# A change to a kernel

A Trainium2 kernel in raw Bass. Each change is traced through the code before it is run; then its result is given, and at the end why.

## The inputs

From the reference program:

~~~python
D_MODEL = 1024
BATCH = 1
SEQ = 512
DEPTH = 1
PLE_DIM = 256
EPS = 1e-6
GLA_HEADS = 4
GLA_DK = D_MODEL // 2 // GLA_HEADS
GLA_DV = D_MODEL // GLA_HEADS
GLA_RANK = 16
GLA_TAU = 16.0
GLA_CHUNK = 64
GLA_QK_W = GLA_HEADS * GLA_DK
GLA_V_W = GLA_HEADS * GLA_DV
ATT_GROUPS = ((128, 1), (512, 4), (2048, 16))
ATT_HEADS_PER_GROUP = 4
ATT_HEAD_DIM = 128
N_ATT_GROUPS = len(ATT_GROUPS)
N_ATT_HEADS = N_ATT_GROUPS * ATT_HEADS_PER_GROUP
ATT_W = ATT_HEADS_PER_GROUP * ATT_HEAD_DIM
ATT_BLOCK = 128
REL_BUCKETS = 32
REL_MAX_DIST = 2048
D_FF = 4 * D_MODEL
NEG_INF = -1e30
SPLIT_SIZES = (GLA_QK_W, GLA_QK_W, GLA_V_W, GLA_V_W, GLA_RANK,
               N_ATT_GROUPS * 3 * ATT_W, 2 * D_MODEL)
IN_COLS = sum(SPLIT_SIZES)
DEPTH_2 = 2
CHUNK = 64
A_HEADS = 4
A_WIDTH = D_MODEL
A_HEAD_DIM = A_WIDTH // A_HEADS
CONV_WIDTH = 4
B_HEADS = 8
B_WIDTH = D_MODEL
B_HEAD_DIM = B_WIDTH // B_HEADS
SB_BLOCK = 128
POOL_WINDOWS = (2, 4, 8, 16)
C_GROUPS = len(POOL_WINDOWS)
def setup_inputs(seed=0):
    out = dict(first_inputs(seed))
    for name, value in second_inputs(seed + 1).items():
        if name != "x":
            out[name + "_2"] = value
    return out
def setup_inputs(seed=0):
    import zlib
    import numpy as np
    out = dict(_drawn_inputs(seed))
    spreads = {}
    factors = {'ln1': 2.82,
     'b_a': 2.754,
     'gla_gn': 5.937,
     'ln3': 200.0,
     'post_norm_g_2': 2.889,
     'bias_i_2': 64.0,
     'head_norm_g_2': 4.201,
     'ln2': 7.067,
     'p': 3.075,
     'w_pp': 3.098,
     'w_pg': 4.45}
    for name, (base, spread) in spreads.items():
        noise = np.random.default_rng([zlib.crc32(name.encode()), seed]).standard_normal(out[name].shape)
        drawn = base * np.exp(spread * noise) if base else spread * noise
        out[name] = __import__('jax').numpy.asarray(drawn.astype(out[name].dtype))
    for name, factor in factors.items():
        out[name] = (out[name] * factor).astype(out[name].dtype)
    return out
~~~

## The kernel

This version passes the check below. Parts that the changes do not touch are left out, as marked.

~~~python
from contextlib import ExitStack
import numpy as np
import concourse.bass as bass
from concourse import mybir
F32 = mybir.dt.float32
F32R = mybir.dt.float32r
U32 = mybir.dt.uint32
ACT = mybir.ActivationFunctionType
ALU = mybir.AluOpType
AX = mybir.AxisListType.X
P = 128
SEQ = 512
MT = SEQ // P
D = 1024
KD = D // P
NCOL = 512
# ... lines 17 to 23 left out
REL_BUCKETS, REL_MAX_DIST = 32, 2048
D_FF, PLE = 4 * D, 256
LSTM_HEADS, LSTM_HD, CONV = 4, 256, 4
LO_AT = 32
SB_HEADS = 8
POOL_WINDOWS = (2, 4, 8, 16)
# ... lines 30 to 33 left out
KEYS = (2 * P, P, P)
# ... lines 35 to 37 left out
    half = REL_BUCKETS // 2
# ... lines 39 to 59 left out
def plan_slabs(W):
    slabs = []
    def slab(name, w, col, row=0, rows=D, banks=MT):
# ... lines 63 to 109 left out
    for at, name in enumerate(("lstm_k", "lstm_v")):
# ... lines 111 to 113 left out
    for at, name in enumerate(("lstm_o", "lstm_z")):
        for i in range(2):
            slab(name, w_ab, (3 + at) * D + i * NCOL)
    for half in range(2):
        for at, name in enumerate(("sb_q", "sb_k", "sb_v")):
# ... lines 119 to 128 left out
    def pool_mix(g):
# ... lines 130 to 139 left out
    first = bank0 = used0 = 0
    filled = [0] * 4
    for at, s in enumerate(slabs):
        s.at, s.first, s.bank0, s.used0, s.end = at, first, bank0, used0, bank0 + s.banks
# ... lines 144 to 152 left out
def two_blocks(nc, W, out):
    slabs = plan_slabs(W)
    by_name = {}
# ... lines 156 to 160 left out
    with ctx:
        def sb(name, shape, dt=F32):
            return ctx.enter_context(nc.sbuf_tensor(name, shape, dt))
        def sem(name):
            return ctx.enter_context(nc.semaphore(name))
# ... lines 166 to 185 left out
        cols = sb("cols", [P, 140])
# ... lines 187 to 189 left out
        rstd = sb("rstd", [P, 16])
        scale = sb("scale", [P, MT])
# ... lines 192 to 198 left out
        lstm_den = sb("lstm_den", [P, 16])
        lstm_m = sb("lstm_m", [LSTM_HEADS, MT + 1])
# ... lines 201 to 205 left out
        def view(at, *shape):
            n = int(np.prod(shape))
            assert at + n <= ARENA, (at, shape)
            v = arena[:, at:at + n]
            names = "abc"[:len(shape)]
            if len(shape) == 1:
                return v
            return v.rearrange(f"p ({' '.join(names)}) -> p {' '.join(names)}", **{c: k for c, k in zip(names, shape)})
# ... lines 214 to 229 left out
        ln1_row, ln2_row, pre1_row = view(8192, D), view(20480, D), view(4096, D)
# ... lines 231 to 248 left out
        lstm_q, lstm_k = view(0, KD, SEQ), view(4096, KD, SEQ)
        conv_raw = view(8192, 4, SEQ)
        lstm_v, k_wa = view(8192, MT, LSTM_HEADS * (LSTM_HD + 1)), view(12304, MT, D)
        lstm_c = view(16400, 2 * LSTM_HEADS, LSTM_HD + 1)
# ... lines 253 to 259 stand in the diff
        if_rows = view(16400 + 8 * SEQ, SEQ)[0:2 * LSTM_HEADS, :]
        lstm_reset = view(21008, SEQ)
        lstm_h, gate_tmp = view(4096, MT, D), view(17408, 2, SEQ)
        sb_q, sb_k = [view(8192, 4, SEQ), view(4096, 4, SEQ)], [view(10240, 4, SEQ), view(6144, 4, SEQ)]
        sb_v, sb_o = [view(12288, MT, SEQ), view(14336, MT, SEQ)], view(0, MT, D)
        sb_l, sb_at = view(16384, 2, SEQ), view(17408, 2, SEQ)
        sb_gate = view(12288, MT, SEQ)
        y, y_gain = view(8192, MT, D), view(0, MT, D)
        post_row = [view(16384, D), view(17408, D)]
        odd_z = view(0, 16, SEQ)
# ... lines 270 to 272 left out
        LN3, GN, HN, BA, PS, CONV_AT = 0, 8, 16, 24, 28, 44
# ... lines 274 to 278 left out
        proj_full, proj_free = sem("proj_full"), sem("proj_free")
# ... lines 280 to 293 left out
        x_final, x_half = sem("x_final"), sem("x_half")
# ... lines 295 to 310 left out
        lstm_if_copied, lstm_f_moved = sem("lstm_if_copied"), sem("lstm_f_moved")
        lstm_f_ready, lstm_l1 = sem("lstm_f_ready"), sem("lstm_l1")
# ... lines 313 to 319 stand in the diff
        lstm_gated, ya_ready = sem("lstm_gated"), sem("ya_ready")
# ... lines 321 to 323 left out
        pre1_loaded = sem("pre1_loaded")
# ... lines 325 to 339 left out
        ALL = slice(0, MT)
        def tile(m):
            return slice(m, m + 1)
# ... lines 343 to 371 left out
        LOOP_SLABS = slabs[first_up.at:first_up.at + 6]
# ... lines 373 to 444 left out
            def step(ins):
                steps[0] += 1
                ins.then_inc(pool_step, 1)
                pool.wait_ge(pool_step, steps[0])
# ... lines 449 to 479 left out
        def _(act):
            steps = [0]
            def step(ins):
                steps[0] += 1
                ins.then_inc(act_step, 1)
                act.wait_ge(act_step, steps[0])
# ... lines 486 to 491 left out
            def prepare(end_):
                while prepared[0] < end_:
                    w_hi_of(prepared[0])
                    prepared[0] += 1
            def ahead(s):
                until = s
                while until.at + 1 < len(slabs) and (until is s or until.n == 0):
                    until = slabs[until.at + 1]
                prepare(s.first + s.n)
                prepare(min(until.first + until.n, s.first + s.n + RING - 2))
            def bank(s, c):
                act.wait_ge(proj_full, s.bank0 + c + 1)
                return proj[:, s.phys(c), :]
# ... lines 505 to 531 left out
            def sum_squares(src, m, half, what=0, scratch=None):
                col = (what * 2 + half) * MT + m
                return act.activation(squares[:, col if scratch is None else scratch, :], src[:, m, half * NCOL:(half + 1) * NCOL], ACT.Square,
                                      accum_out=stat[:, col:col + 1])
# ... lines 536 to 560 left out
            def own_root(src, s, m):
                act.wait_ge(proj_free, s.bank0 + m + 1)
                step(sum_squares(src, m, 1))
                root_of_rest(m, MT + m, 2 * MT + m).then_inc(root_ready, 1)
            def next_root(m):
                act.wait_ge(x_half, m + 1)
                step(sum_squares(x, m, 0, 1, scratch=m))
                step(mean_part(slice(2 * MT + m, 2 * MT + m + 1), slice(3 * MT + m, 3 * MT + m + 1)))
                act.wait_ge(x_final, MT + m + 1)
                step(sum_squares(x, m, 1, 1, scratch=MT + m))
                root_of_rest(MT + m, 3 * MT + m, 3 * MT + m).then_inc(root2_ready, 1)
            def token_hi(name, m, s=None):
                if s is not None:
                    act.wait_ge(proj_full, s.bank0 + m + 1)
                for b in range(2):
                    act.wait_ge(turned, TURN_AT[name] + 2 * m + b + 1)
                    act.copy(act_hi[:, 4 * b:4 * b + 4, m * P:(m + 1) * P],
                             work[:, 2 * (m % 2) + b, :].rearrange("p (k t) -> p k t", t=P)).then_inc(act_hi_ready, 1)
# ... lines 579 to 695 left out
            for h in range(ATT_HEADS):
# ... lines 697 to 699 left out
                act.copy(att_pt[0][:, 0:512], work[:, 0, :]).then_inc(pt_copied[0], 1)
                act.copy(att_pt[0][:, 512:7 * P], work[:, 1, 0:3 * P]).then_inc(pt_copied[0], 1)
            act.preload_act_table_set("sigmoid_and_others")
            for i, s in enumerate(by_name["mix_gate"]):
                ahead(s)
                for c in range(4):
                    act.activation(mix[:, 4 * i + c, :], bank(s, c), ACT.Sigmoid).then_inc(proj_free, 1)
# ... lines 707 to 711 left out
            ahead(by_name["att_out"][1])
            fill_hi("act", ACT_AT["mix"], KD, src=mix, ready=(mix_ready, lambda k: k + 1), k0=4)
            mixes = by_name["mix_out"]
            ahead(mixes[0])
            act.wait_ge(aux_ready, AUX_AT["att"] + 4)
# ... lines 717 to 729 stand in the diff
            def mlp_turned(full, n, par, n0):
                for c in range(4):
# ... lines 732 to 738 left out
            ups, downs = by_name["mlp_up"], by_name["mlp_down"]
# ... lines 740 to 742 left out
            s0 = LOOP_SLABS[0]
# ... lines 744 to 776 left out
            first, second = by_name["ple_gate"]
            prepare(by_name["ple_p"][1].first + by_name["ple_p"][1].n)
            half_squared(x, 1, (proj_free, downs[-1].bank0)).then_inc(sums_ready, 1)
# ... lines 780 to 782 left out
            for i, s in enumerate(by_name["ple_p"]):
                for m in range(MT):
                    act.copy(ple_pp[:, m, i * NCOL:(i + 1) * NCOL], bank(s, m)).then_inc(proj_free, 1)
                if i == 0:
                    fill_hi("act", ACT_AT["ln3"], KD, turn=TURN_AT["ln3"], gain=LN3, k0=4)
                    prepare(first.first + 6)
            def embedding_gate(s, m, n):
# ... lines 790 to 798 stand in the diff
            act.wait_ge(gate_scale_ready, 1)
# ... lines 800 to 829 stand in the diff
            prepare(by_name["lstm_q"][1].first + KD)
            act.wait_ge(lstm_f_ready, 1)
# ... lines 832 to 838 stand in the diff
            act.activation(row["emt"], row["emt"], ACT.Exp, scale=-1.0).then_inc(lstm_exps, 1)
# ... lines 840 to 854 stand in the diff
            v4 = lstm_v.rearrange("p m (h c) -> p m h c", h=LSTM_HEADS)
            for h in range(LSTM_HEADS):
                if h + 1 < LSTM_HEADS:
                    for s, j in heads_beside[h + 2]:
                        prepare(s.first + j + 1)
# ... lines 860 to 866 left out
                for s, j in heads_beside[h + 1]:
                    if j == s.n - 1:
                        i = by_name["lstm_v"].index(s)
                        for m in range(MT):
                            act.activation(v4[:, m, 2 * i:2 * i + 2, 0:LSTM_HD],
                                           bank(s, m).rearrange("p (h c) -> p h c", h=2), ACT.Copy,
                                           scale=even_r[:, m:m + 1]).then_inc(proj_free, 1)
# ... lines 874 to 947 left out
            for r in range(2):
                act.dma_start(post_row[r], bass.AP(W["post_norm_g_2"].tensor, r * D, [[0, P], [1, D]]))\
                   .then_inc(post_loaded, 16)
            act.dma_start(pre1_row, bass.AP(W["pre_norm_g_2"].tensor, D, [[0, P], [1, D]])).then_inc(pre1_loaded, 16)
# ... lines 952 to 965 stand in the diff
                ahead(s)
                for c in range(4):
                    act.activation(odd_z[:, 4 * i + c, :], bank(s, c), ACT.Silu).then_inc(proj_free, 1)
            def pool_hi_of(n):
                act.wait_ge(pool_done, n + 1)
                act.copy(aux(n % 8)[0], pooled[:, n % 4, :]).then_inc(aux_hi_ready, 1)
            for g, s in enumerate(by_name["pool_in"]):
                ahead(s)
                for c in range(4):
                    if g:
                        act.wait_ge(pool_done, 4 * (g - 1) + c + 1)
                    act.copy(pool_raw[:, c, POOL_PAD:PADDED], bank(s, c)).then_inc(proj_free, 1)
                if g + 1 == len(POOL_WINDOWS):
                    fill_hi("act", ACT_AT["mixa"], KD, src=odd_z, after=end("pool_in"),
# ... lines 980 to 990 stand in the diff
            ahead(by_name["odd_out0"][1])
            halves_squared(y, by_name["odd_out1"])
            for m in range(MT):
                own_root(y, by_name["odd_out1"][1], m)
        @block.vector
        def _(vec):
            steps = [0]
            def step(ins):
                steps[0] += 1
                ins.then_inc(vec_step, 1)
                vec.wait_ge(vec_step, steps[0])
            def bank(s, c):
                vec.wait_ge(proj_full, s.bank0 + c + 1)
                return proj[:, s.phys(c), :]
            def fill_lo(pair, base, n, turn=False, gain=None, src=None, k0=0):
                hi_sem, sem_ = (act_hi_ready, act_ready) if pair == "act" else (aux_hi_ready, aux_ready)
                for k in range(k0, n):
# ... lines 1008 to 1010 left out
                    if gain is None:
                        vec.tensor_tensor(lo, v, hi.bitcast(F32), ALU.subtract).then_inc(sem_, 1)
# ... lines 1013 to 1021 left out
            def token_scale(name, which=ALL):
                vec.wait_ge(root_ready, ROOT_AT[name] + which.start + 1)
                return vec.reciprocal(rstd[:, which], root[:, which])
            def second_scale(name, which=ALL):
                vec.wait_ge(root2_ready, SUMS2_AT[name] + which.start + 1)
                second = slice(MT + which.start, MT + which.stop)
                step(vec.reciprocal(rstd[:, second], root[:, second]))
            def add_to_x(s, i, m):
                xm = x[:, m, i * NCOL:(i + 1) * NCOL]
                vec.tensor_tensor(xm, xm, bank(s, m), ALU.add).then_inc(proj_free, 1)
            def normed(name, m, src, by, gains):
                for half in range(2):
                    h_ = slice(half * NCOL, (half + 1) * NCOL)
                    vec.scalar_tensor_tensor(normed_x[name][:, m, h_], src[:, m, h_], by, gains[:, h_], ALU.mult, ALU.mult)\
                       .then_inc(x_normed, 1)
            def token_lo(name, m):
                for b in range(2):
                    k, t = slice(4 * b, 4 * b + 4), slice(m * P, (m + 1) * P)
                    vec.wait_ge(act_hi_ready, ACT_AT[name] + 2 * m + b + 1)
                    vec.tensor_tensor(act_lo[:, k, t], work[:, 2 * (m % 2) + b, :].rearrange("p (k t) -> p k t", t=P),
                                      act_hi[:, k, t].bitcast(F32), ALU.subtract).then_inc(act_ready, 1)
# ... lines 1043 to 1203 left out
            def through_gate(s, first):
                for c in range(4):
                    t = mix[:, first + c, :]
                    vec.tensor_tensor(t, t, bank(s, c), ALU.mult).then_inc(proj_free, 1)
            def mixed(s, first):
                for c in range(4):
                    t, u = mix[:, first + c, :], mix[:, KD + first + c, :]
                    vec.wait_ge(proj_free, s.bank0 + c + 1)
                    vec.tensor_tensor(t, t, u, ALU.add).then_inc(mix_ready, 1)
# ... lines 1213 to 1218 left out
            through_gate(att1, KD + 4)
            mixed(att1, 4)
            fill_lo("act", ACT_AT["mix"], KD, src=mix, k0=4)
            mixes = by_name["mix_out"]
# ... lines 1223 to 1235 stand in the diff
                    vec.wait_ge(proj_free, full + (c + 1))
                    if n0 + c >= 2:
# ... lines 1238 to 1242 left out
                    vec.tensor_tensor(lo, relu_sq[:, c % 2, :], hi.bitcast(F32), ALU.subtract).then_inc(aux_ready, 1)
            def mlp_add(full, i):
                for m in range(MT):
                    xm = x[:, m, i * NCOL:(i + 1) * NCOL]
                    vec.wait_ge(proj_full, full + (m + 1))
                    vec.tensor_tensor(xm, xm, proj[:, m, :], ALU.add).then_inc(proj_free, 1)
# ... lines 1249 to 1267 left out
            token_scale("ln3").then_inc(gate_scale_ready, 1)
            fill_lo("act", ACT_AT["ln3"], KD, turn=True, gain=LN3, k0=4)
            def embedded(i, m):
                s, n = by_name["ple_gate"][i], i * MT + m
                part = slice(i * NCOL, (i + 1) * NCOL)
                vec.wait_ge(proj_free, s.bank0 + m + 1)
                g_, xm = ple_sig[:, n % 4, :], x[:, m, part]
                step(vec.tensor_tensor(g_, g_, ple_pp[:, m, part], ALU.mult))
                vec.tensor_tensor(xm, xm, g_, ALU.add).then_inc(ple_done, 1)
                vec.wait_ge(ple_done, n + 1)
                vec.tensor_tensor(normed_x["pre0"][:, m, part], xm, even_row[:, part], ALU.mult).then_inc(x_normed, 1)
            def final_gain(i, m):
                part = slice(i * NCOL, (i + 1) * NCOL)
# ... lines 1281 to 1295 stand in the diff
            vec.scalar_tensor_tensor(scale[:], stat[:, ALL], EPS, scale[:], ALU.mult, ALU.add).then_inc(scale_ready, 1)
            vec.wait_ge(root2_ready, 1)
# ... lines 1298 to 1302 left out
            for m in range(MT):
                vec.tensor_scalar(x[:, m, :], ple_pp[:, m, :], rstd[:, m:m + 1], None, ALU.mult).then_inc(x_final, 1)
            vec.wait_ge(r_row_full, 1)
            step(vec.tensor_copy(even_r_row, work[:, 0, :]))
            H = LSTM_HEADS
            def raw_rows(n):
                s = (by_name["lstm_q"] + by_name["lstm_k"])[n]
                for c in range(4):
                    if n:
                        vec.wait_ge(conv_done, 4 * (n - 1) + c + 1)
                    vec.tensor_tensor(conv_raw[:, c, :], bank(s, c), even_r_row, ALU.mult).then_inc(proj_free, 1)
            def convolve(n, c):
                at, i = n // 2, n % 2
                s = (by_name["lstm_q"] + by_name["lstm_k"])[n]
                u, o_ = conv_raw[:, c, :], (lstm_q, lstm_k)[at][:, 4 * i + c, :]
# ... lines 1318 to 1324 stand in the diff
                    if back < CONV - 1:
                        step(ins)
# ... lines 1327 to 1345 stand in the diff
            step(vec.tensor_tensor(row["a"], row["i"], row["b"], ALU.subtract))
            for c in range(MT):
                t0, t1 = c * P, (c + 1) * P
                step(vec.tensor_tensor_scan(row["e"][:, t0:t1], row["a"][:, t0:t1], row["a"][:, t0:t1],
                                            lstm_m[:, c:c + 1], ALU.max, ALU.max))
# ... lines 1351 to 1371 stand in the diff
            vec.tensor_tensor(parts["inter"][LO_AT:LO_END, :], row["inter"], parts["inter"][0:H, :].bitcast(F32), ALU.subtract)\
               .then_inc(parts_ready, 1)
            raw_rows(2)
# ... lines 1375 to 1377 left out
            vec.tensor_copy(decay[:, 0:MT * H], work[:, 1, 0:MT * H]).then_inc(lstm_cols_ready, 1)
# ... lines 1379 to 1385 left out
            vec.wait_ge(conv_done, 16)
            step(vec.memset(va[:, :, :, LSTM_HD:LSTM_HD + 1], 1.0))
            for h in range(H):
                vec.wait_ge(neg_e_full, h + 1)
                vec.tensor_tensor(lstm_w[:, h % 2, :].rearrange("p (m t) -> p m t", m=MT),
                                  work[:, 1, :].rearrange("p (m t) -> p m t", m=MT),
                                  upto_neg[:].unsqueeze(1).to_broadcast([P, MT, P]), ALU.add).then_inc(w_masked, 1)
# ... lines 1393 to 1435 left out
            for i, s in enumerate(by_name["lstm_o"]):
                for m in range(MT):
                    vec.wait_ge(proj_free, s.bank0 + m + 1)
                    h_ = lstm_h[:, m, i * NCOL:(i + 1) * NCOL]
# ... lines 1440 to 1443 left out
            for i, s in enumerate(by_name["lstm_z"]):
                for m in range(MT):
                    vec.wait_ge(proj_free, s.bank0 + m + 1)
                    for hh in range(2):
                        h = 2 * i + hh
                        h_ = lstm_h[:, m, h * LSTM_HD:(h + 1) * LSTM_HD]
# ... lines 1450 to 1477 left out
            def gated(i):
                vec.wait_ge(sb_o_copied, SB_UNITS // 2 * (i + 1))
                for m in range(MT):
                    vec.wait_ge(proj_free, by_name["sb_z"][i].bank0 + m + 1)
                    o_ = sb_o[:, m, i * NCOL:(i + 1) * NCOL]
                    vec.tensor_tensor(o_, o_, sb_gate[:, m, :], ALU.mult).then_inc(yb_ready, 1)
            def first_half_out(name, i):
                s = by_name[name][i]
                for m in range(MT):
                    vec.tensor_copy(y[:, m, i * NCOL:(i + 1) * NCOL], bank(s, m)).then_inc(proj_free, 1)
# ... lines 1488 to 1490 left out
            for i in range(SB_STEPS + 1):
# ... lines 1492 to 1495 left out
                for s, j in beside[i]:
# ... lines 1497 to 1504 left out
                    elif s is by_name["even_out0"][0]:
                        first_half_out("even_out0", 0)
            gated(1)
            first_half_out("even_out0", 1)
            def layer_out(name, first, second):
# ... lines 1510 to 1544 stand in the diff
            def pool_lo_of(n):
                vec.wait_ge(aux_hi_ready, AUX_AT["pool"] + n + 1)
                hi, lo = aux(n % 8)
                vec.tensor_tensor(lo, pooled[:, n % 4, :], hi.bitcast(F32), ALU.subtract).then_inc(aux_ready, 1)
# ... lines 1549 to 1554 left out
            for g, s in enumerate(by_name["pool_in"]):
# ... lines 1556 to 1558 left out
                for c in range(4):
                    if g and c == 3 - g:
                        pool_mixed(g - 1)
                    vec.wait_ge(proj_free, s.bank0 + c + 1)
# ... lines 1563 to 1579 left out
        def _(pe):
# ... lines 1581 to 1613 left out
            def slab_by_banks(s, pair, groups, before=None, tokens_ready=None):
# ... lines 1615 to 1634 left out
            ONE_BY_ONE, TWO_BY_TWO, LAST_TWO = ((0,), (1,), (2,), (3,)), ((0, 1), (2, 3)), ((0,), (1,), (2, 3))
            def features_by_half(s, name, before):
# ... lines 1637 to 1655 left out
            def turn_tokens(name, m):
                for b in range(2):
                    pe.wait_ge(x_normed, normed_count(name, m, b))
                    if m >= 2:
                        pe.wait_ge(act_ready, ACT_AT[name] + 2 * (m - 2) + b + 1)
                    for k in range(4 * b, 4 * b + 4):
                        ins = pe.transpose(work[:, 2 * (m % 2) + b, (k % 4) * P:(k % 4 + 1) * P],
                                           normed_x[name][:, m, k * P:(k + 1) * P], ident[:])
                    ins.then_inc(turned, 1)
            def slabs_of(name, kind, pair="act", ready=None, skip=0):
                ss = by_name[name][skip:]
                s0 = ss[0]
# ... lines 1668 to 1693 left out
            def ahead_of(tile):
                def before(k):
# ... lines 1696 to 1700 left out
            def early_tiles(name, at):
                def before(c, j):
                    if (c, j) in at:
                        turn_tokens(name, at.index((c, j)))
                return before
            def late_tiles(name, at):
                def before(half, j):
                    if half == 0 and j in at:
                        turn_tokens(name, MT - len(at) + at.index(j))
                return before
# ... lines 1711 to 1784 left out
            for g in range(3):
# ... lines 1786 to 1793 left out
                for h in range(ATT_HEADS):
# ... lines 1795 to 1797 left out
                    for z in range(4):
                        q_ = att_q[:, h, natural(z)]
                        if g == 0:
                            k0 = max(z - 1, 0) * P
                            n_ = P if z == 0 else 2 * P
                            o_ = work[:, 2 * (h % 2) + z // 2, (z % 2) * 2 * P:(z % 2) * 2 * P + n_]
# ... lines 1804 to 1825 left out
            def probs_turned(u):
                h, g = u // 3, u % 3
                pe.wait_ge(p_scaled, u + 1)
                if g == 0:
                    if h:
                        pe.wait_ge(pt_copied[2], h)
                    for at, (z, kb) in enumerate(pairs):
                        k0 = z * KEYS[0] + (0 if kb < z else P)
# ... lines 1834 to 1868 left out
            slab(by_name["att_out"][0], "features", pair="aux0", ready=(aux_ready, AUX_AT["att"]), before=two_tiles)
            slabs_of("gla_out", "features", ready=ready_act("gla"))
# ... lines 1871 to 1882 stand in the diff
                for at, s in enumerate(LOOP_SLABS):
                    t = at // 3
# ... lines 1885 to 1903 left out
            slab(downs[last + 1], "tokens", pair="aux1", before=after_two)
            ple0, ple1 = by_name["ple_p"]
            slab(ple0, "tokens", pair="aux0", ready=(aux_ready, AUX_AT["p"]))
# ... lines 1907 to 1922 stand in the diff
            k0, k1 = by_name["lstm_k"]
            slab(k0, "features")
            pe.wait_ge(lstm_exps, 4)
            pe.wait_ge(act_ready, ACT_AT["pre0"] + KD)
# ... lines 1927 to 1940 left out
            pe.wait_ge(parts_ready, 2)
            for h in range(H):
                pe.wait_ge(conv_silu, 8 + 2 * h + 2)
# ... lines 1944 to 2027 left out
            for i in range(SB_STEPS + 1):
# ... lines 2029 to 2036 left out
                    weights_turned(i - 1)
                if 2 <= i < SB_STEPS:
# ... lines 2039 to 2046 stand in the diff
                slab(mixes[g], "features", pair=f"aux{g % 2}", ready=(aux_ready, AUX_AT["pool"] + 4 * g))
            slab(ins_[0], "features")
            for g in range(1, len(POOL_WINDOWS)):
# ... lines 2050 to 2080 left out
~~~

## The check

Each version is built for the chip and then run in the instruction-level simulator with its race detector on. The run must end, and the outputs must be finite and agree with the reference within bounds. A version can fail by a data race, a semaphore race, a deadlock, NaN or inf, wrong values, a read of memory that it has not written, or a refusal by the build. The simulator fills memory that was never written with NaN and refuses most reads of bytes that still belong to an earlier tile.

## Change 1, to the kernel above

~~~diff
--- before.py
+++ after.py
@@ -253,7 +253,7 @@
         lstm_s, lstm_w = view(18456, 4, SEQ), view(20504, 2, SEQ)
         row = {k: view(16400 + i * SEQ, SEQ)[0:LSTM_HEADS, :] for i, k in enumerate(
             ("i", "f", "min", "l1", "b", "a", "e", "wa", "emt"))}
-        row["neg_e"], row["inter"] = row["l1"], row["min"]
+        row["inter"] = row["min"]
         LO_END = LO_AT + LSTM_HEADS
         parts = {name: nc.alloc_sbuf_tensor_at(f"parts_{name}", [LO_END, SEQ], F32R, offset=arena_at + 4 * at)
                  for name, at in (("neg_e", 21528), ("inter", 22040))}
@@ -313,7 +313,7 @@
         lstm_rows, lstm_exps = sem("lstm_rows"), sem("lstm_exps")
         inter_hi, parts_ready = sem("inter_hi"), sem("parts_ready")
         lstm_cols_full, lstm_cols_ready = sem("lstm_cols_full"), sem("lstm_cols_ready")
-        conv_done, conv_silu = sem("conv_done"), sem("conv_silu")
+        conv_tap, conv_done, conv_silu = sem("conv_tap"), sem("conv_done"), sem("conv_silu")
         qk_full, neg_e_full, inter_full, lstm_kt_full = sem("qk_full"), sem("neg_e_full"), sem("inter_full"), sem("lstm_kt_full")
         w_masked, w_ready, s_ready, q_inter = sem("w_masked"), sem("w_ready"), sem("s_ready"), sem("q_inter")
         lstm_kt_ready, lstm_upd_full, lstm_c_ready = sem("lstm_kt_ready"), sem("lstm_upd_full"), sem("lstm_c_ready")
@@ -717,13 +717,17 @@
             act.dma_start(ln2_row, bass.AP(W["ln2"].tensor, 0, [[0, P], [1, D]])).then_inc(ln2_row_loaded, 16)
             halves_squared(x, mixes)
             s, up0 = mixes[1], by_name["mlp_up"][0]
-            for m in range(MT):
-                own_root(x, s, m)
-                prepare(up0.first + (0, 0, 2, 8)[m])
-                if m:
-                    token_hi("ln2", m - 1, s)
-                prepare(up0.first + (0, 0, 6, 8)[m])
-            token_hi("ln2", MT - 1, s)
+            own_root(x, s, 0)
+            token_hi("ln2", 0, s)
+            own_root(x, s, 1)
+            prepare(up0.first + 4)
+            token_hi("ln2", 1, s)
+            prepare(up0.first + 7)
+            own_root(x, s, 2)
+            own_root(x, s, 3)
+            prepare(up0.first + KD)
+            token_hi("ln2", 2, s)
+            token_hi("ln2", 3, s)
             act.dma_start(ple_in, W["p"][0, 0].rearrange("(m p) c -> p m c", p=P)).then_inc(ple_loaded, 16)
             act.dma_start(ln_f_row, bass.AP(W["ln_f"].tensor, 0, [[0, P], [1, D]])).then_inc(ple_loaded, 16)
             act.dma_start(even_row, bass.AP(W["pre_norm_g_2"].tensor, 0, [[0, P], [1, D]])).then_inc(ple_loaded, 16)
@@ -790,9 +794,10 @@
                 if n >= 4:
                     act.wait_ge(ple_done, n - 3)
                 act.activation(ple_sig[:, n % 4, :], bank(s, m), ACT.Sigmoid, scale=rstd[:, m:m + 1]).then_inc(proj_free, 1)
-            def both_squared(m, half):
+            def x_squared(m, half):
                 act.wait_ge(ple_done, half * MT + m + 1)
-                sum_squares(x, m, half)
+                return sum_squares(x, m, half)
+            def gain_squared(m, half):
                 act.wait_ge(x_gain_ready, half * MT + m + 1)
                 return sum_squares(ple_pp, m, half, what=1)
             ahead(first)
@@ -800,30 +805,42 @@
             for m in range(MT):
                 embedding_gate(first, m, m)
             prepare(second.first + second.n)
-            both_squared(0, 0)
-            both_squared(1, 0)
+            x_squared(0, 0)
+            x_squared(1, 0)
             embedding_gate(second, 0, MT)
-            both_squared(2, 0)
-            both_squared(3, 0)
+            x_squared(2, 0)
+            x_squared(3, 0)
+            token_hi("pre0", 0, second)
             embedding_gate(second, 1, MT + 1)
-            token_hi("pre0", 0, second)
             q0 = by_name["lstm_q"][0]
+            prepare(q0.first + 3)
+            token_hi("pre0", 1, second)
+            prepare(q0.first + 7)
             embedding_gate(second, 2, MT + 2)
-            prepare(q0.first + 2)
-            token_hi("pre0", 1, second)
-            prepare(q0.first + 5)
             embedding_gate(second, 3, MT + 3)
             prepare(q0.first + KD)
             sqrt_table()
             token_hi("pre0", 2, second)
             token_hi("pre0", 3, second)
             for m in range(MT):
-                ins = both_squared(m, 1)
+                x_squared(m, 1)
+            for half in range(2):
+                for m in range(MT):
+                    ins = gain_squared(m, half)
             ins.then_inc(sums_ready, 1)
             act.wait_ge(scale_ready, 1)
             second_root(scale[:], 0, MT, eps=eps_sq_col)
             token_root("ln_f")
-            prepare(by_name["lstm_q"][1].first + 4)
+            conv_slabs = by_name["lstm_q"] + by_name["lstm_k"]
+            def first_tap(n):
+                for c in range(4):
+                    at, i = n // 2, n % 2
+                    act.wait_ge(proj_free, conv_slabs[n].bank0 + c + 1)
+                    tap = CONV_AT + (CONV - 1) * 16 + 8 * at + 4 * i + c
+                    act.activation((lstm_q, lstm_k)[at][:, 4 * i + c, :], conv_raw[:, c, :], ACT.Copy,
+                                   scale=cols[:, tap:tap + 1]).then_inc(conv_tap, 1)
+            prepare(by_name["lstm_q"][1].first + 6)
+            first_tap(0)
             act.preload_act_table_set("natural_log_exp_and_others")
             act.wait_ge(lstm_if_copied, 1)
             act.dma_start(row["f"], if_rows[LSTM_HEADS:]).then_inc(lstm_f_moved, 16)
@@ -832,7 +849,18 @@
             step(act.activation(row["l1"], row["f"], ACT.Abs))
             step(act.activation(row["l1"], row["l1"], ACT.Exp, scale=-1.0))
             act.activation(row["l1"], row["l1"], ACT.Ln, bias=1.0).then_inc(lstm_l1, 1)
-            prepare(by_name["lstm_k"][0].first + 3)
+            def convolved(n):
+                for c in range(4):
+                    act.wait_ge(conv_done, 4 * n + c + 1)
+                    t = (lstm_q, lstm_k)[n // 2][:, 4 * (n % 2) + c, :]
+                    act.activation(t, t, ACT.Silu).then_inc(conv_silu, 1)
+            k0, k1 = by_name["lstm_k"]
+            prepare(k0.first + 3)
+            convolved(0)
+            prepare(k0.first + 7)
+            first_tap(1)
+            prepare(k0.first + KD)
+            act.preload_act_table_set("natural_log_exp_and_others")
             act.wait_ge(lstm_rows, 1)
             act.activation(row["inter"], row["inter"], ACT.Exp).then_inc(lstm_exps, 1)
             act.activation(row["wa"], row["wa"], ACT.Exp).then_inc(lstm_exps, 1)
@@ -840,15 +868,13 @@
             act.activation(lstm_dec[:], lstm_dec[:], ACT.Exp).then_inc(lstm_exps, 1)
             act.wait_ge(lstm_exps, 4)
             act.copy(parts["inter"][0:LSTM_HEADS, :], row["inter"]).then_inc(inter_hi, 1)
-            conv_slabs = by_name["lstm_q"] + by_name["lstm_k"]
-            def convolved(n):
-                for c in range(4):
-                    act.wait_ge(conv_done, 4 * n + c + 1)
-                    t = (lstm_q, lstm_k)[n // 2][:, 4 * (n % 2) + c, :]
-                    act.activation(t, t, ACT.Silu).then_inc(conv_silu, 1)
-            for n, s in enumerate(conv_slabs[1:]):
-                convolved(n)
-                ahead(s)
+            prepare(k1.first + 4)
+            convolved(1)
+            prepare(k1.first + KD)
+            first_tap(2)
+            convolved(2)
+            ahead(k1)
+            first_tap(3)
             for s, j in heads_beside[0] + heads_beside[1]:
                 prepare(s.first + j + 1)
             convolved(3)
@@ -952,14 +978,22 @@
             fill_hi("act", ACT_AT["yb"], KD, turn=TURN_AT["yb"], after=end("sb_z"), beside=by_name["even_out1"][0])
             halves_squared(y, by_name["even_out1"])
             s, z0 = by_name["even_out1"][1], by_name["odd_z"][0]
-            for m in range(MT):
-                own_root(y, s, m)
-                prepare(z0.first + (0, 0, 2, 7)[m])
-                if m:
-                    token_hi("pre1", m - 1, s)
-                next_root(m)
-                prepare(z0.first + (0, 0, 5, 8)[m])
-            token_hi("pre1", MT - 1, s)
+            own_root(y, s, 0)
+            next_root(0)
+            token_hi("pre1", 0, s)
+            own_root(y, s, 1)
+            prepare(z0.first + 2)
+            next_root(1)
+            prepare(z0.first + 5)
+            token_hi("pre1", 1, s)
+            prepare(z0.first + 7)
+            own_root(y, s, 2)
+            own_root(y, s, 3)
+            prepare(z0.first + KD)
+            next_root(2)
+            next_root(3)
+            token_hi("pre1", 2, s)
+            token_hi("pre1", 3, s)
             prepare(z0.first + KD)
             act.preload_act_table_set("silu_and_others")
             for i, s in enumerate(by_name["odd_z"]):
@@ -980,11 +1014,18 @@
                             ready=(proj_free, lambda k: by_name["pool_mix"][k // 4].bank0 + k % 4 + 1))
                 if g:
                     ahead(by_name["pool_mix"][g - 1])
+                out0, mix3 = by_name["odd_out0"][0], by_name["pool_mix"][3]
+                if g + 1 == len(POOL_WINDOWS):
+                    prepare(out0.first + 4)
                 for c in range(4):
                     pool_hi_of(4 * g + c)
-                    if c == 1 and g + 1 < len(POOL_WINDOWS):
+                    if g + 1 == len(POOL_WINDOWS):
+                        prepare((out0.first + KD, mix3.first + 2, mix3.first + 4, mix3.first + 4)[c])
+                    elif c == 1:
                         prepare(by_name["pool_in"][g + 1].first + KD)
             ahead(by_name["odd_out0"][0])
+            for m in range(MT):
+                act.copy(y[:, m, 0:NCOL], bank(by_name["odd_out0"][0], m)).then_inc(proj_free, 1)
             ahead(by_name["pool_mix"][3])
             fill_hi("aux", AUX_AT["mixb"], KD, src=odd_z[:, KD:2 * KD, :], after=end("pool_mix"),
                     ready=(proj_free, lambda k: by_name["pool_mix"][2 + k // 4].bank0 + k % 4 + 1))
@@ -1223,13 +1264,21 @@
             for m in range(MT):
                 add_to_x(mixes[0], 0, m)
             vec.wait_ge(ln2_row_loaded, 16)
-            for m in range(MT):
-                add_to_x(mixes[1], 1, m)
-                if m:
-                    token_lo("ln2", m - 1)
+            def normed_ln2(m):
                 step(token_scale("ln2", tile(m)))
                 normed("ln2", m, x, rstd[:, m:m + 1], ln2_row)
-            token_lo("ln2", MT - 1)
+            add_to_x(mixes[1], 1, 0)
+            normed_ln2(0)
+            add_to_x(mixes[1], 1, 1)
+            token_lo("ln2", 0)
+            normed_ln2(1)
+            token_lo("ln2", 1)
+            add_to_x(mixes[1], 1, 2)
+            add_to_x(mixes[1], 1, 3)
+            normed_ln2(2)
+            normed_ln2(3)
+            token_lo("ln2", 2)
+            token_lo("ln2", 3)
             ups, downs = by_name["mlp_up"], by_name["mlp_down"]
             def mlp_rest(full, n, par, n0):
                 for c in range(4):
@@ -1281,15 +1330,22 @@
                 vec.tensor_tensor(ple_pp[:, m, part], x[:, m, part], ln_f_row[:, part], ALU.mult).then_inc(x_gain_ready, 1)
             for m in range(MT):
                 embedded(0, m)
-                final_gain(0, m)
-            for m in range(MT):
-                embedded(1, m)
-                if m:
-                    token_lo("pre0", m - 1)
-                if m == MT - 1:
+            for pair in ((0, 1), (2, 3)):
+                for m in pair:
+                    embedded(1, m)
+                for m in pair:
                     token_lo("pre0", m)
-                final_gain(1, m)
+            for i in range(2):
+                for m in range(MT):
+                    final_gain(i, m)
             vec.memset(ones, 1.0)
+            step(vec.memset(lstm_reset, 1.0))
+            step(vec.memset(lstm_reset.rearrange("p (m t) -> p m t", m=MT)[:, :, 0:1], 0.0))
+            step(vec.memset(lstm_m[:, 0:1], 0.0))
+            step(vec.memset(lstm_den[:, 0:1], 0.0))
+            zeros = lstm_den[0:LO_END, 0:1].to_broadcast([LO_END, SEQ])
+            step(vec.tensor_copy(parts["neg_e"][:], zeros))
+            step(vec.tensor_copy(parts["inter"][:], zeros))
             token_sums("ln_f")
             step(vec.tensor_tensor(scale[:], stat[:, 2 * MT:3 * MT], stat[:, 3 * MT:4 * MT], ALU.add))
             vec.wait_ge(sums_added, SUMS_AT["ln_f"] + 1)
@@ -1318,7 +1374,7 @@
                 vec.wait_ge(proj_free, s.bank0 + c + 1)
                 tap = [cols[:, CONV_AT + k * 16 + 8 * at + 4 * i + c:CONV_AT + k * 16 + 8 * at + 4 * i + c + 1]
                        for k in range(CONV)]
-                step(vec.tensor_scalar(o_, u, tap[CONV - 1], None, ALU.mult))
+                vec.wait_ge(conv_tap, 4 * n + c + 1)
                 for back in range(1, CONV):
                     ins = vec.scalar_tensor_tensor(o_[:, back:], u[:, 0:SEQ - back], tap[CONV - 1 - back], o_[:, back:],
                                                    ALU.mult, ALU.add)
@@ -1327,19 +1383,17 @@
                 ins.then_inc(conv_done, 1)
             raw_rows(0)
             convolve(0, 0)
+            convolve(0, 1)
             s = by_name["lstm_if"][0]
             wait_used(vec, (s, s.n - 1))
             step(vec.tensor_tensor(if_rows, work[0:2 * H, 1, :], even_r_row[0:2 * H, :], ALU.mult))
             vec.tensor_scalar(row["i"], if_rows[0:H], lstm_b[:, 0:1], None, ALU.add).then_inc(lstm_if_copied, 1)
-            convolve(0, 1)
+            convolve(0, 2)
             vec.wait_ge(lstm_f_moved, 16)
             vec.tensor_scalar(row["f"], row["f"], lstm_b[:, 1:2], None, ALU.add).then_inc(lstm_f_ready, 1)
-            convolve(0, 2)
+            convolve(0, 3)
             vec.wait_ge(lstm_f_ready, 1)
             step(vec.tensor_scalar(row["min"], row["f"], 0.0, None, ALU.min))
-            step(vec.memset(lstm_reset, 1.0))
-            step(vec.memset(lstm_reset.rearrange("p (m t) -> p m t", m=MT)[:, :, 0:1], 0.0))
-            step(vec.memset(lstm_m[:, 0:1], 0.0))
             vec.wait_ge(lstm_l1, 1)
             step(vec.tensor_tensor(row["min"], row["min"], row["l1"], ALU.subtract))
             step(vec.tensor_tensor_scan(row["b"], lstm_reset[0:H, :], row["min"], 0.0, ALU.mult, ALU.add))
@@ -1351,21 +1405,15 @@
                 step(vec.tensor_tensor(lstm_m[:, c + 1:c + 2], row["b"][:, t1 - 1:t1], row["e"][:, t1 - 1:t1], ALU.add))
             def chunks(r):
                 return row[r].rearrange("p (m t) -> p m t", m=MT)
+            raw_rows(1)
             e_last = chunks("e")[:, :, P - 1:P]
-            step(vec.memset(lstm_den[:, 0:1], 0.0))
-            zeros = lstm_den[0:LO_END, 0:1].to_broadcast([LO_END, SEQ])
-            step(vec.tensor_copy(parts["neg_e"][:], zeros))
-            step(vec.tensor_copy(parts["inter"][:], zeros))
-            step(vec.tensor_scalar(row["neg_e"], row["e"], -1.0, None, ALU.mult))
-            step(vec.tensor_copy(parts["neg_e"][0:H, :], row["neg_e"]))
-            vec.tensor_tensor(parts["neg_e"][LO_AT:LO_END, :], row["neg_e"], parts["neg_e"][0:H, :].bitcast(F32), ALU.subtract)\
-               .then_inc(parts_ready, 1)
+            step(vec.tensor_scalar(parts["neg_e"][0:H, :], row["e"], -1.0, None, ALU.mult))
+            vec.scalar_tensor_tensor(parts["neg_e"][LO_AT:LO_END, :], row["e"], -1.0, parts["neg_e"][0:H, :].bitcast(F32),
+                                     ALU.mult, ALU.subtract).then_inc(parts_ready, 1)
             vec.tensor_tensor(chunks("inter"), lstm_m[:, 0:MT].unsqueeze(2).to_broadcast([H, MT, P]), chunks("e"), ALU.subtract)
             vec.tensor_tensor(chunks("wa"), chunks("a"), e_last.to_broadcast([H, MT, P]), ALU.subtract)
             vec.tensor_tensor(row["emt"], row["b"], row["e"], ALU.add)
             vec.tensor_tensor(lstm_dec[:], lstm_m[:, 0:MT], e_last[:, :, 0], ALU.subtract).then_inc(lstm_rows, 1)
-            convolve(0, 3)
-            raw_rows(1)
             for c in range(4):
                 convolve(1, c)
             vec.wait_ge(inter_hi, 1)
@@ -1510,35 +1558,52 @@
                 if name == "post0":
                     fill_lo("act", ACT_AT["yb"], KD, turn=True)
                 else:
-                    first_half_out("odd_out0", 0)
                     pool_mixed(3)
                     fill_lo("aux", AUX_AT["mixb"], KD, src=odd_z[:, KD:2 * KD, :])
                     first_half_out("odd_out0", 1)
                 vec.wait_ge(proj_free, end(first))
                 vec.wait_ge(post_loaded, 32)
-                for i, s in enumerate(by_name[second]):
+                s0, s1 = by_name[second]
+                def summed(s, i, m):
                     part = slice(i * NCOL, (i + 1) * NCOL)
+                    vec.tensor_tensor(y[:, m, part], y[:, m, part], bank(s, m), ALU.add).then_inc(proj_free, 1)
+                    vec.wait_ge(proj_free, s.bank0 + m + 1)
+                    step(vec.tensor_tensor(y_gain[:, m, part], y[:, m, part],
+                                           post_row[0 if name == "post0" else 1][:, part], ALU.mult))
+                def into_x(m):
+                    step(token_scale(name, tile(m)))
+                    for half, done in ((0, x_half), (1, x_final)):
+                        h_ = slice(half * NCOL, (half + 1) * NCOL)
+                        vec.scalar_tensor_tensor(x[:, m, h_], y_gain[:, m, h_], rstd[:, m:m + 1], x[:, m, h_], ALU.mult, ALU.add)\
+                           .then_inc(done, 1)
+                def next_normed(m):
+                    second_scale("pre1", tile(m))
+                    normed("pre1", m, x, rstd[:, MT + m:MT + m + 1], pre1_row)
+                for m in range(MT):
+                    summed(s0, 0, m)
+                if name == "post1":
                     for m in range(MT):
-                        vec.tensor_tensor(y[:, m, part], y[:, m, part], bank(s, m), ALU.add).then_inc(proj_free, 1)
-                        vec.wait_ge(proj_free, s.bank0 + m + 1)
-                        step(vec.tensor_tensor(y_gain[:, m, part], y[:, m, part],
-                                               post_row[0 if name == "post0" else 1][:, part], ALU.mult))
-                        if i == 0:
-                            continue
-                        step(token_scale(name, tile(m)))
-                        for half, done in ((0, x_half), (1, x_final)):
-                            h_ = slice(half * NCOL, (half + 1) * NCOL)
-                            vec.scalar_tensor_tensor(x[:, m, h_], y_gain[:, m, h_], rstd[:, m:m + 1], x[:, m, h_], ALU.mult, ALU.add)\
-                               .then_inc(done, 1)
-                        if name == "post0":
-                            if m:
-                                token_lo("pre1", m - 1)
-                            else:
-                                vec.wait_ge(pre1_loaded, 16)
-                            second_scale("pre1", tile(m))
-                            normed("pre1", m, x, rstd[:, MT + m:MT + m + 1], pre1_row)
+                        summed(s1, 1, m)
+                        into_x(m)
+                    return
+                summed(s1, 1, 0)
+                into_x(0)
+                vec.wait_ge(pre1_loaded, 16)
+                next_normed(0)
+                summed(s1, 1, 1)
+                token_lo("pre1", 0)
+                into_x(1)
+                next_normed(1)
+                token_lo("pre1", 1)
+                for m in (2, 3):
+                    summed(s1, 1, m)
+                for m in (2, 3):
+                    into_x(m)
+                for m in (2, 3):
+                    next_normed(m)
+                for m in (2, 3):
+                    token_lo("pre1", m)
             layer_out("post0", "even_out0", "even_out1")
-            token_lo("pre1", MT - 1)
             step(vec.memset(pool_raw[:, :, 0:POOL_PAD], 0.0))
             step(vec.memset(pool_sum[:, :, 0:POOL_PAD], 0.0))
             n = 0
@@ -1871,12 +1936,12 @@
             slab(by_name["att_out"][1], "features", pair="aux0")
             s = by_name["mix_out"][0]
             slab(s, "tokens", ready=ready_act("mix"))
-            slab_by_banks(by_name["mix_out"][1], "act", ONE_BY_ONE, before=early_tiles("ln2", [(2, 1), (3, 1), (3, 7)]))
+            slab_by_banks(by_name["mix_out"][1], "act", LAST_TWO, before=early_tiles("ln2", [(1, 7), (2, 4)]))
             ups, downs = by_name["mlp_up"], by_name["mlp_down"]
             def down_pair(g):
                 for i in range(2):
                     slab(downs[2 * g + i], "tokens", pair=f"aux{g % 2}", ready=(aux_ready, AUX_AT["mlp"] + 4 * g))
-            features_by_half(ups[0], "ln2", late_tiles("ln2", [4]))
+            features_by_half(ups[0], "ln2", late_tiles("ln2", [4, 6]))
             slab(ups[1], "features")
             down_pair(0)
             with pe.Fori(0, LOOP_TURNS) as i:
@@ -1907,16 +1972,16 @@
             turned_x(downs[-1], range(4, KD))
             slab(ple1, "tokens", pair="aux0")
             slab(by_name["ple_gate"][0], "tokens", ready=ready_act("ln3"))
-            slab_by_banks(by_name["ple_gate"][1], "act", ONE_BY_ONE, before=early_tiles("pre0", [(2, 3), (3, 1), (3, 6)]))
-            def last_tile(half, j):
-                if (half, j) == (0, 3):
-                    turn_tokens("pre0", MT - 1)
+            slab_by_banks(by_name["ple_gate"][1], "act", LAST_TWO, before=early_tiles("pre0", [(1, 7), (2, 5)]))
+            def last_tiles(half, j):
+                if half == 0 and j in (3, 6):
+                    turn_tokens("pre0", 2 + (3, 6).index(j))
                 elif (half, j) == (1, 6):
                     pe.wait_ge(r_diag_ready, 1)
                     for m in range(MT):
                         ins = pe.matmul(work[:, 0, natural(m)], ones, even_diag[:, natural(m)], start=True, stop=True)
                     ins.then_inc(r_row_full, 1)
-            features_by_half(by_name["lstm_q"][0], "pre0", last_tile)
+            features_by_half(by_name["lstm_q"][0], "pre0", last_tiles)
             narrow_slab(by_name["lstm_if"][0], work[:, 1, :])
             slab(by_name["lstm_q"][1], "features")
             H = LSTM_HEADS
@@ -2039,8 +2104,8 @@
                     values(i - 2)
             pe.wait_ge(yb_ready, 2 * MT)
             slab(by_name["even_out1"][0], "tokens", ready=ready_act("yb"), before=turn(sb_o, act_ready, ACT_AT["yb"]))
-            slab_by_banks(by_name["even_out1"][1], "act", ONE_BY_ONE, before=early_tiles("pre1", [(2, 3), (3, 1)]))
-            features_by_half(by_name["odd_z"][0], "pre1", late_tiles("pre1", [1, 6]))
+            slab_by_banks(by_name["even_out1"][1], "act", LAST_TWO, before=early_tiles("pre1", [(2, 2), (2, 6)]))
+            features_by_half(by_name["odd_z"][0], "pre1", late_tiles("pre1", [6, 7]))
             slabs_of("odd_z", "features", skip=1)
             ins_, mixes = by_name["pool_in"], by_name["pool_mix"]
             def mix_group(g):
~~~

### Trace

1. Hunks in order.
   - `row["neg_e"]` alias of `l1` goes.
   - New semaphore `conv_tap`.
   - ACT ln2 order: `own_root`, `token_hi` and `prepare` regrouped as 0, 1, (2,3).
   - `both_squared` is split into `x_squared` and `gain_squared`; ple gates and pre0 turns are reordered.
   - `first_tap(n)` moves the first convolution multiply to ACT; `convolved` is interleaved with the row work.
   - ACT pre1 is regrouped.
   - ACT copies `odd_out0[0]` into `y`, and pool prepares change.
   - Vector ln2, ple and pre1 mirror this. The memsets of `lstm_reset`, `lstm_m` and `lstm_den` and the zero fills of `parts` move up. `parts["neg_e"]` is made straight from `e`.
   - `layer_out` is split into helpers.
   - PE uses `LAST_TWO` with new turn places.

2. ln2: can PE, ACT and vector wait in a ring? PE runs groups (0), (1), (2,3) and turns tile 0 at (1,7), tile 1 at (2,4).
   - Tile 0 needs x_normed from `normed_ln2(0)`, which needs `own_root(x, s, 0)`, which needs only bank 0 freed by `add_to_x(mixes[1], 1, 0)`.
   - ACT then waits in `token_hi("ln2", 0, s)` for turned, given at (1,7).
   - `own_root(1)` needs bank 1, complete after (1,7). `normed_ln2(1)` follows, and (2,4) can go.
   - `prepare(up0.first + 4)` stands after `own_root(1)`, so PE can finish mix_out[1] without it.
   - Tiles 2 and 3 turn in up0 half 0 at j=4 and j=6. They need token_lo 0 and 1, which vector issues before `add_to_x(mixes[1], 1, 2)`. Up0 tiles 0..6 are prepared before `own_root(2)`.
   - `late_tiles` with two entries gives m = 2, 3. No cycle shows. The group loop is left out; the index 2 names the last group either as group number or as first bank.

3. Does `token_hi` overwrite act_hi columns still being read? `act.wait_ge(proj_full, s.bank0 + m + 1)` covers bank m, the only reader of those token columns in this slab. For m=2 that is the joint group, and bank 2 must be full. Closed.

4. ple.
   - Gate n=4 waits ple_done 1, gate n=7 waits 4: slot n%4 has been read by then.
   - `token_hi("pre0", 0, second)` now precedes gate (second,1). It needs the turn at (1,7), which needs embedded(1,0), which needs gate (second,0), already issued.
   - Turn (2,5) needs gate (second,1), which precedes `prepare(q0.first + 3)`.
   - q0 turns at j=3 and j=6 need embedded(1,2) and (1,3) and token_lo 0 and 1; vector issues the latter first.
   - x_normed increments remain half 0 m 0..3, then half 1 m 0..3.

5. Do the sums keep their counts? `final_gain` now runs i outer, m inner, after all `embedded`, so x_gain_ready i*4+m+1 matches `act.wait_ge(x_gain_ready, half * MT + m + 1)`. The overwrite of `ple_pp` follows the last read of it on the same engine. `sums_ready` hangs on the last gain square, and ACT is strict FIFO.

6. Early memsets.
   - `lstm_reset` is arena 21008..21520; parts are 21528..22040 and 22040..22552. The rows end at 21008 (emt: 20496+512), so no row write destroys them.
   - All are written before use: the scan reads lstm_reset later, `zeros` follows the lstm_den step, and the lo halves land at partitions 32..35.
   - Could ple data such as `ple_pp`, `ones` or the diagonal live at 21008..22552? Those views are left out. The printed ln2_row (20480..21504) is dead, and pre0 tiles were turned before the last token_lo. No overlap is shown.

7. `first_tap`, with numbers.
   - n=0: waits proj_free of q0 bank c, incremented by the `raw_rows` instruction that wrote conv_raw c; writes lstm_q 0..3; conv_tap reaches 4. Vector waits `4 * n + c + 1`, then adds three taps from index back onwards. Values match the removed multiply.
   - Transitive order through vector also covers old contents of arena 0..2048: `step(vec.tensor_copy(even_r_row, ...))` precedes.
   - n=1: `raw_rows(1)` overwrites conv_raw c after conv_done c+1, itself after conv_tap c+1, so the ACT read is finished.
   - n=3: conv_tap 13..16, then conv_done 13..16. One producer, rising waits.
   - The scale is a [P,1] column, a legal ACT operand.

8. Is the LSTM order free of a cycle?
   - ACT: tap(0), l1, convolved(0), tap(1), wait lstm_rows, exps, inter_hi, convolved(1), tap(2), convolved(2), ahead(k1), tap(3).
   - Vector: raw(0), convolve(0,0..1), if, (0,2), f, (0,3), l1, scan, raw(1), lstm_rows, convolve(1), inter_hi, parts, raw(2).
   - tap(1) needs raw(1), which needs l1 and q1 full. Neither stands behind tap(1). lstm_rows does not need tap(1), while convolve(1) does, and it comes before inter_hi; ACT reaches that after tap(1).
   - k1 tiles are prepared before tap(2). PE on k0 needs only banks freed by raw(1). Consistent.

9. `parts["neg_e"]`: hi = rounded -e, and lo = e·(-1) - hi, as before. Both inputs start in quadrant 0, so the VectorE hang condition on two SBUF inputs is not met. The step between them orders the read. `l1` has no neg_e reader left in the printed code.

10. pre1. PE waits at (2,6) for x_normed of tile 1, which needs `next_root(1)`, behind `prepare(z0.first + 2)`. By (2,6) six tiles of even_out1[1] are past, so that prepare needs a ring of about four; `ahead` with `RING - 2` implies a usefully larger one. Tiles 2 and 3 turn at z0 j=6,7, after token_lo 0 and 1. Vector's `into_x(2)`, `into_x(3)`, then `next_normed` match ACT's `own_root` 2,3 then `next_root` 2,3. x_half counts 3, 4 agree.

11. odd_out0[0] freed by ACT, next slab by vector: can proj_free be counted out of order?
   - The old vector order was out0[0], then `pool_mixed(3)`, so mix3 follows on PE. If a features slab keeps all four banks open, mix3 is full only after PE has seen all four ACT frees. The slab loop is left out; mix_gate (ACT) beside the attention gate products (vector) shares proj_free in the same way.
   - Vector reads y only after `vec.wait_ge(proj_free, end(first))`, which includes the four ACT copies.

12. Does that ACT write of y (8192..12288) meet a live pool buffer? ACT has waited pool_done 16, so raw and sums are finished. `pool_lo_of` may still read `pooled`, so an overlap of `pooled` with y would race. Its place is left out, so no fault follows. odd_z is 0..8192, disjoint.

13. Do the pool prepares block? `prepare(mix3.first + 4)` precedes pool_hi 15 and asks for ring tiles up to out0.first+11 - RING. That is harmless as long as those tiles lie before mix3's; RING is left out.

14. Weighing: no printed line gives a certain fault. The riskiest new access is ACT's first tap into lstm_q, closed by `vec.wait_ge(conv_tap, 4 * n + c + 1)` and the proj_free wait. What remains is unseen placement (steps 6, 12) and ring length. A pass is the forecast.

Verdict before the run: it passes the check (chance of passing: 69 in 100).

### Result

The version passed the check. It also gave the right result on a Trainium2 chip.

## Why change 1 passed

A near version read memory that it had not written, or went out of bounds:

~~~text
RuntimeError: Attempt to read data for sbuf tensor parts_neg_e_53 (id: 45) accessed memory that's potentially conflicting with
  - arena (line 163, 
~~~

From that version to this one:

~~~diff
--- before.py
+++ after.py
@@ -258,5 +258,4 @@
         parts = {name: nc.alloc_sbuf_tensor_at(f"parts_{name}", [LO_END, SEQ], F32R, offset=arena_at + 4 * at)
                  for name, at in (("neg_e", 21528), ("inter", 22040))}
-        parts_made = view(21528, 2 * SEQ)[0:LO_END, :]
         if_rows = view(16400 + 8 * SEQ, SEQ)[0:2 * LSTM_HEADS, :]
         lstm_reset = view(21008, SEQ)
@@ -1344,5 +1343,8 @@
             step(vec.memset(lstm_reset.rearrange("p (m t) -> p m t", m=MT)[:, :, 0:1], 0.0))
             step(vec.memset(lstm_m[:, 0:1], 0.0))
-            step(vec.memset(parts_made, 0.0))
+            step(vec.memset(lstm_den[:, 0:1], 0.0))
+            zeros = lstm_den[0:LO_END, 0:1].to_broadcast([LO_END, SEQ])
+            step(vec.tensor_copy(parts["neg_e"][:], zeros))
+            step(vec.tensor_copy(parts["inter"][:], zeros))
             token_sums("ln_f")
             step(vec.tensor_tensor(scale[:], stat[:, 2 * MT:3 * MT], stat[:, 3 * MT:4 * MT], ALU.add))
~~~

The break shown is in the zero fill of `parts`. `parts["neg_e"]` and `parts["inter"]` are separate tensors, made by `nc.alloc_sbuf_tensor_at` over arena elements 21528 to 22552. Later vector lines write only rows 0 to 3 and 32 to 35 of neg_e, and the lo rows of inter; ACT writes inter's rows 0 to 3. Rows 4 to 31 hold nothing but the zero fill.

The near version filled the same bytes with `step(vec.memset(parts_made, 0.0))`, where `parts_made` is a view of `arena`. Its message refuses a read of `parts_neg_e` because of a conflict with `arena`: the bytes belonged to the other tensor. The refused reader is not named; likely it is the PE read spanning the rows, whose line is left out.

This version fills through the tensors' own names: `step(vec.tensor_copy(parts["neg_e"][:], zeros))` and the same for inter. Their source is written just before by `step(vec.memset(lstm_den[:, 0:1], 0.0))`, over all partitions. Printed arena views that are live afterwards stay below: `lstm_reset` ends at 21520 and `lstm_w` at 21528. So nothing printed reclaims the bytes.

The deciding rule, that bytes read through a tensor must for most reads have been written last under its own name, comes from the message and the description of the check.

The trace in hindsight. The forecast was right, but step 14 named the taps as the riskiest access; the near run broke at the zero fill instead. Step 6 checked its addresses and order correctly, yet never asked under which tensor the bytes are written.

Step 2, "needs only bank 0 freed": ACT's queue also holds `halves_squared(x, mixes)` ahead, and `root_of_rest` is left out. Step 8, "needs only banks freed by raw(1)": PE also needs the eighth k0 tile, from `prepare(k0.first + KD)` behind `first_tap(1)`. Neither makes a cycle.

Steps 10 to 13 rested on the left-out ring length, slab loop or pool placement; the pass closes these for the simulator's check, and the chip run gave right values.

To carry over. When a fill is moved or merged over a tensor allocated on top of another, check that it writes through the name later read, not merely the same bytes.
